# A change to a kernel

A Trainium2 kernel in Tile. Each change is traced through the code before it is run; then its result is given, and at the end why.

## The inputs

From the reference program:

~~~python
D_MODEL = 1024
BATCH = 1
SEQ = 512
DEPTH = 4
N_MIXERS = 4
EPS = 1e-6
CONV_WIDTH = 1024
CONV_K = 3
FOX_HEADS = 8
FOX_HEAD_DIM = 128
FOX_WIDTH = FOX_HEADS * FOX_HEAD_DIM
Q_BLOCK = 128
GDN_HEADS = 8
GDN_HEAD_DIM = 128
GDN_WIDTH = GDN_HEADS * GDN_HEAD_DIM
GDN_CONV_K = 4
GDN_CHUNK = 64
SWA_HEADS = 16
SWA_KV_HEADS = 4
SWA_GROUP = SWA_HEADS // SWA_KV_HEADS
SWA_HEAD_DIM = 64
SWA_WIDTH = SWA_HEADS * SWA_HEAD_DIM
SWA_KV_WIDTH = SWA_KV_HEADS * SWA_HEAD_DIM
WINDOW = 128
ROPE_THETA = 10000.0
N_CONV_LAYERS = (DEPTH + 3) // 4
N_FOX_LAYERS = (DEPTH + 2) // 4
N_GDN_LAYERS = (DEPTH + 1) // 4
N_SWA_LAYERS = DEPTH // 4
DEPTH_2 = 1
N_MEM = 256
SB_HEADS = 8
SB_HEAD_DIM = 64
SB_WIDTH = SB_HEADS * SB_HEAD_DIM
ML_HEADS = 4
ML_HEAD_DIM = 128
ML_WIDTH = ML_HEADS * ML_HEAD_DIM
ML_CONV = 4
ML_CHUNK = 128
XA_HEADS = 4
XA_HEAD_DIM = 128
XA_WIDTH = XA_HEADS * XA_HEAD_DIM
N_BRANCH = 3
D_FF = 2816
FF_CONV = 3
IN_TOTAL = sum(IN_SIZES)
_drawn_inputs = setup_inputs
def setup_inputs(seed=0):
    out = dict(first_inputs(seed))
    for name, value in second_inputs(seed + 1).items():
        if name != "x":
            out[name + "_2"] = value
    return out
def setup_inputs(seed=0):
    import zlib
    import numpy as np
    out = dict(_drawn_inputs(seed))
    spreads = {}
    factors = {'swa_sinks': 8.0,
     'g_mix_2': 4.313,
     'ml_conv_b_2': 64.0,
     'ml_b_i_2': 200.0,
     'ml_g_out_2': 34.358,
     'g_mem_2': 8.0,
     'xa_g_q_2': 8.0,
     'xa_g_k_2': 8.0,
     'g_ffn_2': 13.55,
     'ff_conv_b_2': 27.482}
    for name, (base, spread) in spreads.items():
        noise = np.random.default_rng([zlib.crc32(name.encode()), seed]).standard_normal(out[name].shape)
        drawn = base * np.exp(spread * noise) if base else spread * noise
        out[name] = __import__('jax').numpy.asarray(drawn.astype(out[name].dtype))
    for name, factor in factors.items():
        out[name] = (out[name] * factor).astype(out[name].dtype)
    return out
~~~

## The kernel

This version passes the check below. Parts that the changes do not touch are left out, as marked.

~~~python
import math
from collections import OrderedDict
from contextlib import ExitStack, contextmanager
import numpy as np
import concourse.bass as bass
from concourse import mybir
F32 = mybir.dt.float32
F32R = mybir.dt.float32r
BF16 = mybir.dt.bfloat16
I32 = mybir.dt.int32
AF = mybir.ActivationFunctionType
ALU = mybir.AluOpType
AX = mybir.AxisListType
PSUM = bass.MemoryType.PSUM
DRAM = bass.MemoryType.DRAM
P = 128
S = 512
D = 1024
NK = 8
NT = 4
EPS = 1e-6
NEG = -1e30
NW = 3
# ... lines 24 to 43 left out
def pack(inp):
# ... lines 45 to 73 left out
    blk = lambda at, n: fm_units(w[:, at:at + n], range(n // P))
    alt = lambda a, b: np.stack([a, b], axis=1).reshape(-1, P, 1024)
    gates = blk(4104, 3072)
# ... lines 77 to 122 left out
    off, parts, n = {}, [], 0
    for k, v in cols.items():
        off[k] = (n, v.shape[1])
        n += v.shape[1]
        parts.append(v)
# ... lines 128 to 130 left out
    inv = 10000.0 ** (-np.arange(32) / 32.0)
    cons = {
        "c": OrderedDict(
            ident=np.eye(P),
            ones=np.ones((P, P)),
            freq=np.tile(inv, (P, 1)),
        ),
        "c1": OrderedDict(caus=np.where(i[:, None] >= i[None, :], 0.0, NEG)),
        "c2": OrderedDict(
            half=(i[:, None] % 32 // 16) == (np.arange(32)[None, :] // 16),
            e16=(i[:, None] % 16) == np.arange(16)[None, :],
            strict=np.where(i[:, None] > i[None, :], 0.0, NEG),
            causT=np.where(i[:, None] <= i[None, :], 0.0, NEG),
        ),
        "c3": OrderedDict(band=np.where((rel >= 0) & (rel < P), 0.0, NEG)),
        "c4": OrderedDict(
            causT=np.where(i[:, None] <= i[None, :], 0.0, NEG),
            stri01=i[:, None] < i[None, :],
            striT=np.where(i[:, None] < i[None, :], 0.0, NEG),
            ntri=np.where(i[:, None] >= i[None, :], -1.0, 0.0),
        ),
# ... lines 152 to 160 stand in the diff
        n = 0
        for k, v in d.items():
            coff[k] = (grp, n, v.shape[1])
            n += v.shape[1]
        out[grp] = np.concatenate([np.asarray(v, np.float32) for v in d.values()], axis=1)
    out = OrderedDict((k, np.ascontiguousarray(v)) for k, v in out.items())
    return out, off, coff
class Stream:
    def __init__(self, kb, look=NW - 1):
        self.kb, self.look = kb, look
        self.plan, self.ready, self.pos, self.done = [], [], 0, 0
        self.slot, self.unit = 0, None
    def add(self, src, n, base=0):
        for i in range(n):
            self.plan.append(src if n == 1 else src[base + i])
    def fetch(self):
        kb, nc = self.kb, self.kb.nc
        i = self.done
        self.done += 1
        n = self.plan[i].shape[-1]
        raw = kb.wp.tile([P, 1024], F32, tag="raw", name=f"raw{i}", bufs=3)[:, :n]
        nc.sync.dma_start(raw, self.plan[i])
        hi = kb.wp.tile([P, 1024], F32R, tag="whi", name=f"whi{i}", bufs=NW)[:, :n]
        lo = kb.wp.tile([P, 1024], F32R, tag="wlo", name=f"wlo{i}", bufs=NW)[:, :n]
# ... lines 185 to 190 stand in the diff
        c = slice(self.slot % 8 * P, (self.slot % 8 + 1) * P)
        self.slot += 1
        return self.unit[0][:, c], self.unit[1][:, c]
    def next(self):
        while self.done < min(self.pos + 1 + self.look, len(self.plan)):
            self.fetch()
        r = self.ready[self.pos]
        self.ready[self.pos] = None
# ... lines 199 to 227 stand in the diff
        self.off, self.coff = off, coff
        pool = lambda *a, **k: ctx.enter_context(tc.tile_pool(*a, **k))
        self.cp = pool(name="cp", bufs=1)
        self.wp = pool(name="wp", bufs=4)
        self.ap = pool(name="ap", bufs=1)
        self.gs = pool(name="gs", bufs=2)
        self.pj = pool(name="pj", bufs=3, space=PSUM)
        self.uid = 0
        self.lp = self.sp = self.pa = self.stage = None
        self.stage = ("pa", 4)
        nc = self.nc
        a = aps["cols"]
        self.cols = self.cp.tile([P, a.shape[1]], F32, name="cols")
        nc.scalar.dma_start(self.cols, a)
        self.cons = {}
        self.load_cons("c", self.cp)
        self.ident = self.con("ident")
        self.ones = self.con("ones")
        self.nhalf = self.cp.tile([P, 16], F32, name="nhalf")
        nc.gpsimd.memset(self.nhalf, -0.5)
        self.W = Stream(self)
        self.dp = pool(name="dp", bufs=1, space=DRAM)
        self.identb = self.cp.tile([P, P], BF16, name="identb")
        nc.vector.tensor_copy(self.identb, self.ident)
    def load_cons(self, grp, pool):
        a = self.aps[grp]
        t = pool.tile([P, -(-a.shape[1] // 16) * 16], F32, name=f"cons_{grp}")[:, :a.shape[1]]
        self.nc.gpsimd.dma_start(t, a)
        self.cons[grp] = t
    def col(self, key, j=None):
        o, n = self.off[key]
        return self.cols[:, o:o + n] if j is None else self.cols[:, o + j:o + j + 1]
    def con(self, key):
        grp, o, n = self.coff[key]
        return self.cons[grp][:, o:o + n]
    def n(self, s):
        self.uid += 1
        return f"{s}{self.uid}"
    @contextmanager
    def scope(self, cons=None, banks=5):
        old = self.lp, self.sp, self.pa, self.stage
        with ExitStack() as c:
            self.stage = ("pa", banks)
            if banks:
                self.pa = c.enter_context(self.tc.tile_pool(name=self.n("pa"), bufs=banks, space=PSUM))
# ... lines 273 to 277 left out
        self.lp, self.sp, self.pa, self.stage = old
    def big(self, name, dt=F32, bufs=2, shape=None):
        shape = list(shape or [P, S])
        if len(shape) > 2 or shape[1] % 16 == 0:
            return self.lp.tile(shape, dt, tag=name, name=self.n(name), bufs=bufs)
        n = shape[1]
        return self.lp.tile([shape[0], -(-n // 16) * 16], dt, tag=name, name=self.n(name), bufs=bufs)[:, :n]
    def glob(self, name, dt=F32, bufs=1):
        return self.ap.tile([P, S], dt, tag=name, name=self.n(name), bufs=bufs)
    def small(self, shape, name, bufs=4, dt=F32):
        return self.sp.tile(shape, dt, tag=name, name=self.n(name), bufs=bufs)
    def acc(self, name="pj"):
        return self.pj.tile([P, S], F32, tag="pj", name=self.n(name))
    def att(self, name="pa"):
        tag, bufs = self.stage
        return self.pa.tile([P, S], F32, tag=tag, name=self.n(name), bufs=bufs)
    def mm3(self, out, a, b, start, stop):
        nc = self.nc
        (ah, al), (bh, bl) = a, b
        nc.tensor.matmul(out, ah, bh, start=start, stop=False)
        nc.tensor.matmul(out, ah, bl, start=False, stop=False)
        self.last = nc.tensor.matmul(out, al, bh, start=False, stop=stop)
    def split(self, src, name, scale=None, bufs=8, new=None):
        nc = self.nc
        new = new or self.big
        hi = new(name + "h", F32R, bufs)
        lo = new(name + "l", F32R, bufs)
# ... lines 305 to 312 left out
        wh, wl = self.W.next()
        ps = self.acc()
# ... lines 315 to 319 left out
        ps = self.acc()
# ... lines 321 to 324 left out
        ps = [self.acc() for _ in range(min(nt, 3))]
# ... lines 326 to 337 left out
        self.h, self.sq = [], None
# ... lines 339 to 350 left out
    def rstd_col(self, sq, n, scale=None, nt=NT):
        nc = self.nc
        ps = self.att("ms")
        for t in range(nt):
            nc.tensor.matmul(ps[:, t:t + 1], sq[:, t * P:(t + 1) * P], self.ones[:, 0:1], start=True, stop=True)
        m = self.gs.tile([P, NT], F32, tag="ms", name=self.n("ms"))
        if scale is None:
            nc.vector.tensor_scalar(m[:, :nt], ps[:, :nt], 1.0 / n, EPS, ALU.mult, ALU.add)
        else:
            nc.vector.tensor_mul(m, ps[:, :nt], scale)
            nc.vector.tensor_mul(m, m, scale)
            nc.vector.tensor_scalar(m, m, 1.0 / n, EPS, ALU.mult, ALU.add)
        rc = self.gs.tile([P, 16], F32, tag="rcol", name=self.n("rcol"), bufs=3)[:, :NT]
        nc.gpsimd.tensor_tensor(rc[:, :nt], m[:, :nt], self.nhalf[:, :nt], ALU.pow)
        return rc
    def col_bcast(self, rc, name):
        nc = self.nc
        dg = self.glob("sq")
        for t in range(NT):
            nc.vector.tensor_scalar_mul(dg[:, t * P:(t + 1) * P], self.ident, rc[:, t:t + 1])
        ps = self.att("bc")
        nc.tensor.matmul(ps, self.ones, dg, start=True, stop=True)
        b = self.glob(name)
        nc.scalar.copy(b, ps)
        return b
    def norm_end(self):
        self.rc = self.rstd_col(self.sq, D)
        self.rb = self.col_bcast(self.rc, "rb")
    def silu_z(self, bufs=3):
# ... lines 380 to 385 left out
    def silu_z_tanh(self, bufs=3):
# ... lines 387 to 394 left out
    def gate(self, y, z, col=None):
        nc = self.nc
        gg = self.big("gg", bufs=1)
        if col is None:
            nc.vector.tensor_mul(gg, y, z)
        else:
            nc.vector.scalar_tensor_tensor(gg, y, col, z, ALU.mult, ALU.mult)
        return self.split(gg, "g")
# ... lines 403 to 406 left out
    def out_proj(self, g, gain, scale=None):
# ... lines 408 to 430 left out
        rb = self.rb
        r2 = self.big("r2", bufs=1)
        nc.vector.tensor_mul(r2, rb, rb)
        us = [self.big(f"u{i}", bufs=1, shape=[P, S + 2]) for i in range(2)]
# ... lines 435 to 457 left out
        def get(r, bufs=2):
            b = self.big(name, bufs=bufs)
            nc.sync.dma_start(b, d[r:r + 1, :].to_broadcast([P, S]))
            return b
        return get
    def small_fm(self, n, h):
        hi, lo = self.W.next()
        ps = self.acc()
# ... lines 466 to 469 left out
    def fox_layer(self):
        nc = self.nc
        self.norm_end()
        h, rb, rc = self.h, self.rb, self.rc
        H = 8
# ... lines 475 to 495 left out
        for hd in range(H):
# ... lines 497 to 502 left out
            bias = ncb(hd)
# ... lines 504 to 535 left out
            ops = self.att("o")
# ... lines 537 to 551 left out
    def conv_taps(self, u, key, j, n, name="y", bias=None, bufs=2):
        nc = self.nc
        y = self.big(name, bufs=bufs)
        if bias is None:
            nc.vector.tensor_scalar_mul(y, u[:, 0:S], self.col(f"{key}0", j))
        else:
            nc.vector.tensor_scalar(y, u[:, 0:S], self.col(f"{key}0", j), bias, ALU.mult, ALU.add)
        for t in range(1, n):
            nc.vector.scalar_tensor_tensor(y, u[:, t:t + S], self.col(f"{key}{t}", j), y, ALU.mult, ALU.add)
        return y
    def t4(self, src, name, dst=None):
        ps = self.att(name)
        for t in range(NT):
            c = slice(t * P, (t + 1) * P)
            self.nc.tensor.transpose(ps[:, c], src[:, c], self.ident)
        return ps
    def sumsq4(self, ps, name, tmp="sqs"):
        nc = self.nc
        s = self.big(tmp, bufs=1)
        nc.scalar.activation(s, ps, AF.Square)
        r = self.small([P, NT], name)
        nc.vector.tensor_reduce(r, s.rearrange("p (t d) -> p t d", t=NT), AX.X, ALU.add)
        return r
    def rsqrt_small(self, r, scale, eps, name, n=NT):
        nc = self.nc
        m = self.small([P, n], name + "m")
        nc.vector.tensor_scalar(m, r, scale, eps, ALU.mult, ALU.add)
        o = self.small([P, n], name)
        nc.gpsimd.tensor_tensor(o, m, self.nhalf[:, :n], ALU.pow)
# ... lines 581 to 587 stand in the diff
        strict = self.con("strict").unsqueeze(1).to_broadcast([P, NT, P])
        causT = self.con("causT").unsqueeze(1).to_broadcast([P, NT, P])
# ... lines 590 to 704 stand in the diff
            for t in range(NT):
                c = blk[t]
# ... lines 707 to 823 stand in the diff
        nc.vector.tensor_add(d2, d1[:, :, 0], d1[:, :, 1])
        dd = self.dp.tile([P, NT * B], F32, name=self.n("dd"), tag="dd", bufs=2)
        nc.sync.dma_start(dd, d2.rearrange("p t b -> p (t b)"))
# ... lines 827 to 836 stand in the diff
            for a in (slice(0, 2), slice(2, 4)):
# ... lines 838 to 877 stand in the diff
                w = NT * s
                for lo, pair in rows:
                    for t in range(NT):
                        c = slice(t * s, (t + 1) * s)
# ... lines 882 to 896 stand in the diff
        nc = self.nc
        with ExitStack() as c:
            tp = c.enter_context(self.tc.tile_pool(name="rope", bufs=1))
            pi = tp.tile([P, NT], I32, name="pos_i")
            nc.gpsimd.dma_start(pi, self.aps["pos"])
# ... lines 902 to 904 left out
            for t in range(NT):
                nc.vector.tensor_scalar_mul(ang[:, t], self.con("freq"), pf[:, t:t + 1])
            c1, c2 = 6.28125, 0.0019350051879882812
            c3 = 2 * math.pi - c1 - c2
            big = 1.5 * 2.0 ** 23
            for name, quarter in (("sin", 0.0), ("cos", 0.25)):
                k = tp.tile([P, NT, 32], F32, name=f"k_{name}")
                r = self.cp.tile([P, NT, 32], F32, name=f"rope_{name}")
                nc.vector.tensor_scalar(k, ang, 1.0 / (2 * math.pi), quarter, ALU.mult, ALU.add)
                nc.vector.tensor_scalar_add(k, k, big)
                nc.vector.tensor_scalar_add(k, k, -big)
                nc.vector.scalar_tensor_tensor(r, k, -c1, ang, ALU.mult, ALU.add)
                nc.vector.scalar_tensor_tensor(r, k, -c2, r, ALU.mult, ALU.add)
                nc.vector.scalar_tensor_tensor(r, k, -c3, r, ALU.mult, ALU.add)
                if quarter:
                    nc.vector.tensor_scalar_add(r, r, math.pi / 2)
# ... lines 921 to 923 left out
    def swa_layer(self):
        nc = self.nc
        self.stage = ("s", 2)
        self.norm_end()
        h, rb, rc = self.h, self.rb, self.rc
        cr, sr = self.small([P, NT, 64], "cr", 1), self.small([P, NT, 64], "sr", 1)
        for t in range(NT):
            col = rc[:, t:t + 1]
# ... lines 932 to 935 left out
        def rope(ps, t, n, outs):
            p3 = ps.rearrange("p (n d) -> p n d", n=n)
            a, b = self.big("ra", F32, 1, [P, n, 64]), self.big("rb", F32, 1, [P, n, 64])
            bc = lambda v: v.unsqueeze(1).to_broadcast([P, n, v.shape[1]])
# ... lines 940 to 945 left out
        ps = self.tm(h)
# ... lines 947 to 953 left out
        kT, qT = [], []
# ... lines 955 to 1055 left out
        nc.scalar.activation(s, x, AF.Square, scale=self.col("nwf", m))
# ... lines 1057 to 1065 left out
        rc = self.gs.tile([P, 16], F32, tag="rcol", name=self.n("rcol"), bufs=3)[:, :NT]
        nc.vector.tensor_mul(rc, r1, r2)
        self.rc = rc
        self.rb = self.col_bcast(rc, "rb")
# ... lines 1070 to 1072 left out
        hi, lo = pool.tile([P, NK, 256], F32R, name="mem_hi"), pool.tile([P, NK, 256], F32R, name="mem_lo")
# ... lines 1074 to 1092 left out
        with self.scope(banks=2):
# ... lines 1094 to 1167 left out
        h, rb, rc = self.h, self.rb, self.rc
        out = []
        H = 4
# ... lines 1171 to 1283 left out
        h, rb, rc = self.h, self.rb, self.rc
# ... lines 1285 to 1388 left out
        us = [self.big(f"u{i}", F32, 1, [P, S + 2]) for i in range(3)]
# ... lines 1390 to 1406 left out
def build(tc, aps, off, coff, layers=range(6)):
    with ExitStack() as ctx:
        kb = KB(ctx, tc, aps, off, coff)
        nc = tc.nc
        W = kb.W
        plan = [[("w0", 0, 40)], [("w1", 0, 4), ("w1f", 0, 1), ("w1", 4, 36)], [("w2f", 0, 1), ("w2", 0, 40)], [("w3", 0, 28)],
                [("w4m", 0, 8), ("w4", 0, 4), ("w4f", 0, 1), ("w4", 4, 28), ("w5", 0, 44)], [("w6", 0, 66)]]
# ... lines 1414 to 1417 left out
        kb.x = [aps["xT"][k] for k in range(NK)]
# ... lines 1419 to 1428 left out
        for i in range(4):
            if i in layers:
                if i == 3:
                    kb.mp = ctx.enter_context(tc.tile_pool(name="mp", bufs=1))
# ... lines 1433 to 1436 left out
        if 4 in layers:
            if 3 not in layers:
                kb.mp = ctx.enter_context(tc.tile_pool(name="mp", bufs=1))
# ... lines 1440 to 1447 left out
def kernel(**inputs):
# ... lines 1449 to 1451 left out
    arrays, off, coff = pack(inputs)
    nc = _bacc.Bacc("TRN2", target_bir_lowering=False, num_devices=1)
    aps = {}
    for k, v in arrays.items():
        aps[k] = nc.dram_tensor(f"in_{k}_dram", v.shape, mybir.dt.from_np(v.dtype), kind="ExternalInput").ap()
    aps["out"] = nc.dram_tensor("out_0_dram", (NK, P, S), F32, kind="ExternalOutput").ap()
# ... lines 1458 to 1462 left out
~~~

## The check

Each version is built for the chip and then run in the instruction-level simulator with its race detector on. The run must end, and the outputs must be finite and agree with the reference within bounds. A version can fail by a data race, a semaphore race, a deadlock, NaN or inf, wrong values, a read of memory that it has not written, or a refusal by the build. The simulator fills memory that was never written with NaN and refuses most reads of bytes that still belong to an earlier tile. Tile gives a tile its slot at its first write; tiles of one tag take their slots in the order in which the code first writes them, while other ready work may be reordered; a deadlock over slots is found when the kernel is built.

## Change 1, to the kernel above

~~~diff
--- before.py
+++ after.py
@@ -152,9 +152,9 @@
     }
     for s in (16, 32, 64):
         a, b = i[:, None] // s, i[None, :] // s
-        cons["c2"].update({
-            f"bd{s}": a == b, f"odd{s}": a % 2 == 1, f"even{s}": a % 2 == 0,
-            f"off{s}": (a == b + 1) & (a % 2 == 1)})
+        cons["c2"].update({f"odd{s}": a % 2 == 1, f"even{s}": a % 2 == 0})
+        if s == 16:
+            cons["c2"].update(bd16=a == b, off16=(a == b + 1) & (a % 2 == 1))
     coff = {}
     cons["c4"] = OrderedDict((k + "4", v) for k, v in cons["c4"].items())
     for grp, d in cons.items():
@@ -185,6 +185,28 @@
         nc.scalar.copy(hi, raw)
         nc.vector.tensor_sub(lo, raw, hi.bitcast(F32))
         self.ready.append((hi, lo))
+    def load(self, i):
+        assert i == self.done
+        self.done += 1
+        n = self.plan[i].shape[-1]
+        raw = self.kb.wp.tile([P, 1024], F32, tag="raw", name=f"raw{i}", bufs=3)[:, :n]
+        self.kb.nc.sync.dma_start(raw, self.plan[i])
+        self.ready.append((raw, None))
+    def upper(self, i):
+        kb, (raw, _) = self.kb, self.ready[i]
+        hi = kb.wp.tile([P, 1024], F32R, tag="whi", name=f"whi{i}", bufs=NW)[:, :raw.shape[1]]
+        kb.nc.scalar.copy(hi, raw)
+        self.ready[i] = raw, hi
+    def lower(self, i):
+        kb, (raw, hi) = self.kb, self.ready[i]
+        lo = kb.wp.tile([P, 1024], F32R, tag="wlo", name=f"wlo{i}", bufs=NW)[:, :raw.shape[1]]
+        kb.nc.vector.tensor_sub(lo, raw, hi.bitcast(F32))
+        self.ready[i] = hi, lo
+    def take(self):
+        r = self.ready[self.pos]
+        self.ready[self.pos] = None
+        self.pos += 1
+        return r
     def tile(self):
         if self.slot % 8 == 0:
             self.unit = self.next()
@@ -199,29 +221,61 @@
         self.pos += 1
         return r
 class Weave:
-    def __init__(self):
-        self.t, self.chains = 0.0, []
-    def begin(self, chain):
-        self.chains.append([self.t, chain])
-        self.step(self.chains[-1])
-    def step(self, c):
-        r = next(c[1], None)
-        if r is None:
+    LATENCY = {"PE": 0.25, "ACT": 0.15, "DVE": 0.12, "POOL": 0.2}
+    def __init__(self, **banks):
+        self.now = 0.0
+        self.free_at = dict.fromkeys(self.LATENCY, 0.0)
+        self.banks = {k: [0.0] * n for k, n in banks.items()}
+        self.at, self.val = {}, {}
+        self.chains = []
+        self.busy = dict.fromkeys(self.LATENCY, 0.0)
+    def begin(self, chain, rank=1, filler=False):
+        c = [self.now, chain, None, rank, filler]
+        self.chains.append(c)
+        self.resume(c)
+    def resume(self, c):
+        self.now = c[0]
+        c[2] = next(c[1], None)
+        if c[2] is None:
             self.chains.remove(c)
-            return
-        self.t += r[0]
-        c[0] = self.t + r[1]
-    def run(self, filler, cost):
-        more = True
-        while more or self.chains:
-            c = min(self.chains, key=lambda c: c[0], default=None)
-            if c and c[0] <= self.t:
-                self.step(c)
-            elif more:
-                more = next(filler, self) is not self
-                self.t += cost if more else 0.0
+    def put(self, key, val=True):
+        self.at[key], self.val[key] = self.now, val
+    def release(self, bank):
+        self.banks[bank].append(self.now)
+    def start(self, c):
+        what = c[2]
+        if what[0] == "until":
+            return max([c[0]] + [self.at.get(k, math.inf) for k in what[1:]])
+        if what[0] == "sleep":
+            return c[0]
+        if what[0] == "take":
+            return max(c[0], min(self.banks[what[1]], default=math.inf))
+        t = max(c[0], self.free_at[what[0]])
+        if len(what) > 2:
+            t = max(t, min(self.banks[what[2]], default=math.inf))
+        return t + 0.35 if c[4] else t
+    def run(self):
+        while self.chains:
+            c = min(self.chains, key=lambda c: (self.start(c) if c[2][0] in ("until", "sleep", "take") else max(self.start(c), self.free_at[c[2][0]]), c[3]))
+            t = self.start(c)
+            assert t < math.inf, [(c[2], c[0]) for c in self.chains]
+            what = c[2]
+            if what[0] == "until":
+                c[0] = t
+            elif what[0] == "sleep":
+                c[0] = t + what[1]
+            elif what[0] == "take":
+                self.banks[what[1]].remove(min(self.banks[what[1]]))
+                c[0] = t
             else:
-                self.t = c[0]
+                t -= 0.35 if c[4] else 0.0
+                if len(what) > 2:
+                    self.banks[what[2]].remove(min(self.banks[what[2]]))
+                end = t + what[1]
+                self.free_at[what[0]] = end
+                self.busy[what[0]] += what[1]
+                c[0] = end + (0.0 if c[4] else self.LATENCY[what[0]])
+            self.resume(c)
 class KB:
     def __init__(self, ctx, tc, aps, off, coff):
         self.ctx, self.tc, self.nc, self.aps = ctx, tc, tc.nc, aps
@@ -581,7 +635,7 @@
         return o
     def gdn_layer(self):
         nc = self.nc
-        h = self.h
+        h, W = self.h, self.W
         H, NZ = 8, 2
         blk = [slice(t * P, (t + 1) * P) for t in range(NT)]
         v4 = lambda a: a.rearrange("p (t d) -> p t d", t=NT)
@@ -590,115 +644,160 @@
         us = [self.big(f"u{i}", bufs=1, shape=[P, S + 3]) for i in range(2)]
         for u in us:
             nc.gpsimd.memset(u[:, 0:3], 0.0)
-        weave = Weave()
-        done, g = {}, [None] * H
-        turn = [0]
+        wv = self.weave = Weave(pj=3, pa=2, pb=1, po=1, pc=1, inv=1, w=NW - (W.done - W.pos), raw=3, u=2, z=2, heads=2, y0=3, y1=3, y2=3, d=3)
+        g = [None] * H
+        uq = list(us)
         def bank(tag, bufs, name):
             self.stage = (tag, bufs)
             return self.att(name)
         def t4(src, tag, bufs, name):
             self.stage = (tag, bufs)
             return self.t4(src, name)
-        def until(*keys):
-            while any(k not in done for k in keys):
-                yield 0, 0.7
         def norm():
-            yield 0, 2.0
-            self.stage = ("pa", 2)
-            self.rc = self.rstd_col(self.sq, D)
-            yield 0.9, 3.2
-            self.stage = ("pa", 2)
-            self.rb = self.col_bcast(self.rc, "rb")
-            done["rb"] = True
+            yield "sleep", 1.5
+            yield "PE", 0.95, "pa"
+            ps = bank("pa", 2, "ms")
+            for t in range(NT):
+                nc.tensor.matmul(ps[:, t:t + 1], self.sq[:, blk[t]], self.ones[:, 0:1], start=True, stop=True)
+            yield "DVE", 0.15
+            m = self.gs.tile([P, NT], F32, tag="ms", name=self.n("ms"))
+            nc.vector.tensor_scalar(m, ps[:, :NT], 1.0 / D, EPS, ALU.mult, ALU.add)
+            wv.release("pa")
+            yield "POOL", 1.2
+            rc = self.gs.tile([P, 16], F32, tag="rcol", name=self.n("rcol"), bufs=3)[:, :NT]
+            nc.gpsimd.tensor_tensor(rc, m, self.nhalf[:, :NT], ALU.pow)
+            self.rc = rc
+            yield "DVE", 0.8
+            dg = self.glob("sq")
+            for t in range(NT):
+                nc.vector.tensor_scalar_mul(dg[:, blk[t]], self.ident, rc[:, t:t + 1])
+            yield "PE", 0.95, "pa"
+            ps = bank("pa", 2, "bc")
+            nc.tensor.matmul(ps, self.ones, dg, start=True, stop=True)
+            yield "ACT", 0.6
+            self.rb = self.glob("rb")
+            nc.scalar.copy(self.rb, ps)
+            wv.release("pa")
+            wv.put("rb")
         def rates(bps):
-            yield from until("rb")
+            yield "until", "rb"
+            yield "DVE", 0.7
             rows = self.big("E", shape=[40, S])
             xb = self.big("E")
             nc.vector.tensor_mul(xb[:40], bps[:40], self.rb[:40])
+            wv.release("pj")
             nc.gpsimd.memset(rows, 0.0)
-            nc.scalar.activation(rows[:8], xb[:8], AF.Tanh, scale=0.5)
-            nc.vector.tensor_scalar(rows[:8], rows[:8], 0.5, 0.5, ALU.mult, ALU.add)
             A = slice(32, 40)
             nc.vector.tensor_scalar_add(xb[A], xb[A], self.col("gdt")[A])
-            la, lb = self.big("Gb"), xb
+            yield "ACT", 5.5
+            nc.scalar.activation(rows[:8], xb[:8], AF.Tanh, scale=0.5)
+            la, lb = self.big("Gb", bufs=3), xb
             nc.scalar.activation(la[A], xb[A], AF.Abs)
             nc.scalar.preload_act_table_set("natural_log_exp_and_others")
             nc.scalar.activation(la[A], la[A], AF.Exp, scale=-1.0)
             nc.scalar.activation(la[A], la[A], AF.Ln, bias=1.0)
             ea = self.small([P, 1], "ea")
             nc.scalar.activation(ea[A], self.col("gal")[A], AF.Exp)
+            yield "DVE", 4.0
+            nc.vector.tensor_scalar(rows[:8], rows[:8], 0.5, 0.5, ALU.mult, ALU.add)
             nc.vector.tensor_scalar_max(lb[A], xb[A], 0.0)
             nc.vector.tensor_add(lb[A], lb[A], la[A])
             nc.vector.tensor_scalar(lb[A], lb[A], ea[A], -1.0, ALU.mult, ALU.mult)
             for t in range(NT):
                 nc.vector.tensor_tensor_scan(rows[A, blk[t]], self.ones[A], lb[A, blk[t]], 0.0, ALU.mult, ALU.add)
             self.Gb = self.bcast_rows(rows[A], H, "Gb")
-            yield 0, 9.0
+            wv.put("Gb")
+            yield "PE", 0.35, "pa"
             gps = bank("pa", 2, "gc")
             for t in range(NT):
                 nc.tensor.transpose(gps[:, t * 40:(t + 1) * 40], rows[:, blk[t]], self.ident[:40, :40])
+            yield "DVE", 0.7
             gc = self.small([P, NT, 40], "cols", 1)
             nc.vector.tensor_copy(gc, gps[:, :NT * 40].rearrange("p (t c) -> p t c", t=NT))
+            wv.release("pa")
             ng = self.small([P, NT, H], "ng", 1)
             nc.vector.tensor_scalar_mul(ng, gc[:, :, 32:40], -1.0)
             nb = self.small([P, NT, H], "nb", 1)
             nc.vector.tensor_scalar_mul(nb, gc[:, :, 0:8], -1.0)
+            yield "ACT", 0.2
             nbe = self.small([P, NT, H], "nbe", 1)
             nc.scalar.activation(nbe, gc[:, :, 32:40], AF.Exp)
+            yield "DVE", 0.15
             nc.vector.tensor_mul(nbe, nbe, nb)
-            done["rates"] = gc, ng, nb, nbe
-            yield 0.3, 0
+            wv.put("rates", (gc, ng, nb, nbe))
         def conv_silu(ps, i, hd):
-            u = us[turn[0] % 2]
-            turn[0] += 1
+            yield "until", "rb"
+            yield "take", f"y{i}"
+            yield "DVE", 0.65, "u"
+            u = uq.pop(0)
             nc.vector.tensor_mul(u[:, 3:], ps, self.rb)
-            y = self.conv_taps(u, "gw", i * 8 + hd, 4, f"y{i}", bufs=3)
+            wv.release("pj")
+            key = "gw"
+            j = i * 8 + hd
+            y = self.big(f"y{i}", bufs=3)
+            yield "DVE", 0.5
+            nc.vector.tensor_scalar_mul(y, u[:, 0:S], self.col(f"{key}0", j))
+            for t in range(1, 4):
+                yield "DVE", 0.76
+                nc.vector.scalar_tensor_tensor(y, u[:, t:t + S], self.col(f"{key}{t}", j), y, ALU.mult, ALU.add)
+            yield "ACT", 0.6
             nc.scalar.activation(y, y, AF.Silu)
-            return y, u[:, 3:]
+            return y, u
+        def give(u):
+            uq.append(u)
+            wv.release("u")
         def keys(ps, hd):
-            yield from until("rates")
-            gc, ng, nb, nbe = done["rates"]
-            kT, sq = conv_silu(ps, 1, hd)
-            G = self.Gb(hd, 2)
-            dc, dT = self.big("dc", bufs=3), self.big("dT", bufs=3)
-            nc.gpsimd.tensor_sub(v4(dc), strict, v4(G))
-            nc.gpsimd.tensor_add(v4(dT), causT, v4(G))
-            kd = self.small([P, NT], "kd")
-            nc.vector.tensor_add(kd, v4(G)[:, :, P - 1], ng[:, :, hd])
-            nc.scalar.activation(kd, kd, AF.Exp)
-            for t in range(NT):
-                nc.scalar.activation(dc[:, blk[t]], dc[:, blk[t]], AF.Exp, bias=gc[:, t, 32 + hd:33 + hd])
-                nc.scalar.activation(dT[:, blk[t]], dT[:, blk[t]], AF.Exp, bias=ng[:, t, hd:hd + 1])
-            nc.scalar.activation(G, G, AF.Exp)
-            eg = self.small([P, NT], "eg")
-            nc.gpsimd.tensor_copy(eg, v4(G)[:, :, P - 1])
-            yield 0, 6.5
+            kT, u = yield from conv_silu(ps, 1, hd)
+            sq = u[:, 3:]
+            yield "take", "heads"
+            yield "PE", 0.5, "pa"
             kps = t4(kT, "pa", 2, "kt")
             ssk = self.small([P, NT], "ssk", 2)
+            yield "ACT", 0.6
             nc.scalar.activation(sq, kps, AF.Square)
+            yield "DVE", 0.65
             nc.vector.tensor_reduce(ssk, v4(sq), AX.X, ALU.add)
-            rk = self.rsqrt_small(ssk, 1.0, EPS, "rk")
+            give(u)
+            yield "DVE", 0.1
+            m = self.small([P, NT], "rkm")
+            nc.vector.tensor_scalar(m, ssk, 1.0, EPS, ALU.mult, ALU.add)
+            yield "POOL", 1.2
+            rk = self.small([P, NT], "rk")
+            nc.gpsimd.tensor_tensor(rk, m, self.nhalf[:, :NT], ALU.pow)
+            yield "ACT", 1.2
             kn = kT
             for t in range(NT):
                 nc.scalar.activation(kn[:, blk[t]], kps[:, blk[t]], AF.Copy, scale=rk[:, t:t + 1])
-            yield 0.45, 6.0
+            wv.release("pa")
+            yield "PE", 0.5, "pa"
             kps = t4(kn, "pa", 2, "knt")
+            yield "ACT", 0.6
             knT = self.big("knT", bufs=3)
             nc.scalar.copy(knT, kps)
-            done["k", hd] = knT, dT, G
-            yield 0.45, 1.5
+            wv.release("pa")
+            wv.put(("k", hd), knT)
+            yield "until", ("d", hd), "rates"
+            gc, ng, nb, nbe = wv.val["rates"]
+            dc, dT, kd, eg, G = wv.val["d", hd]
+            yield "PE", 0.95, "pa"
             kk = bank("pa", 2, "kk")
             for t in range(NT):
                 nc.tensor.matmul(kk[:, blk[t]], knT[:, blk[t]], knT[:, blk[t]], start=True, stop=True)
+            yield "DVE", 1.1
             for t in range(NT):
                 nc.vector.scalar_tensor_tensor(dc[:, blk[t]], kk[:, blk[t]], nb[:, t, hd:hd + 1], dc[:, blk[t]], ALU.mult, ALU.mult)
-            X = self.block_inverses(dc)
-            nc.gpsimd.tensor_mul(v4(kn)[:, :NT - 1], v4(kn)[:, :NT - 1], kd[:, :NT - 1].unsqueeze(2).to_broadcast([P, NT - 1, P]))
-            yield 0.9, 21.0
+            wv.release("pa")
+            yield "take", "inv"
+            X = yield from self.block_inverses(dc)
+            yield "ACT", 0.9
+            for t in range(NT - 1):
+                nc.scalar.activation(kn[:, blk[t]], kn[:, blk[t]], AF.Copy, scale=kd[:, t:t + 1])
             E = yield from self.unit_inverse_T(dc, X)
-            yield from until(("v", hd), ("q", hd))
-            bv = done["v", hd]
-            At, qd, e2 = done["q", hd]
+            wv.release("inv")
+            yield "until", ("v", hd), ("q", hd)
+            bv = wv.val["v", hd]
+            At, qd, e2 = wv.val["q", hd]
+            yield "take", "po"
             ops = bank("po", 1, "o")
             so = self.small([P, NT], "sso", 2)
             Sx = None
@@ -707,117 +806,218 @@
                 if t == 0:
                     rr = bv[:, c]
                 else:
+                    yield "PE", 0.25, "pc"
                     ks = bank("pc", 1, "ks")
                     nc.tensor.matmul(ks[:, :P], knT[:, c], Sx, start=True, stop=True)
+                    yield "DVE", 0.3
                     rr = self.small([P, P], "r", 2)
                     nc.vector.scalar_tensor_tensor(rr, ks[:, :P], nbe[:, t, hd:hd + 1], bv[:, c], ALU.mult, ALU.add)
-                    nc.tensor.matmul(ops[:, c], qd[:, c], Sx, start=True, stop=False)
-                    yield 0.45, 1.2
+                    wv.release("pc")
+                yield "PE", 0.25, "pc"
                 vn_ps = bank("pc", 1, "vn")
                 nc.tensor.matmul(vn_ps[:, :P], E[:, c], rr, start=True, stop=True)
+                yield "ACT", 0.3
                 vn = self.small([P, P], "vn", 2)
                 nc.scalar.copy(vn, vn_ps[:, :P])
-                yield 0.22, 1.2
+                wv.release("pc")
                 if t < NT - 1:
+                    yield "PE", 0.25, "pc"
                     ds_ps = bank("pc", 1, "ds")
                     nc.tensor.matmul(ds_ps[:, :P], kn[:, c], vn, start=True, stop=True)
+                yield "PE", 0.25 if t == 0 else 0.5
+                if t > 0:
+                    nc.tensor.matmul(ops[:, c], qd[:, c], Sx, start=True, stop=False)
+                nc.tensor.matmul(ops[:, c], At[:, c], vn, start=t == 0, stop=True)
+                if t < NT - 1:
                     Sn = self.small([P, P], "S", 2)
                     if t == 0:
+                        yield "ACT", 0.3
                         nc.scalar.copy(Sn, ds_ps[:, :P])
                     else:
+                        yield "DVE", 0.3
                         nc.vector.scalar_tensor_tensor(Sn, Sx, eg[:, t:t + 1], ds_ps[:, :P], ALU.mult, ALU.add)
+                    wv.release("pc")
                     Sx = Sn
-                nc.tensor.matmul(ops[:, c], At[:, c], vn, start=t == 0, stop=True)
-                jk = self.small([P, P], "jk", 1)
-                nc.scalar.activation(jk, ops[:, c], AF.Square, accum_out=so[:, t:t + 1])
-                if t < NT - 1:
-                    yield 0.45, 1.2
+                wv.begin(squares(ops, so, c, t), 2)
+            yield "sleep", 0.5
+            yield "DVE", 0.1
             m = self.small([P, NT], "rom", 2)
             nc.vector.scalar_tensor_tensor(m, so, 1.0 / P, e2, ALU.mult, ALU.add)
+            yield "POOL", 1.2
             ro = self.small([P, NT], "ro", 2)
             nc.gpsimd.tensor_tensor(ro, m, self.nhalf[:, :NT], ALU.pow)
+            yield "ACT", 1.2
             on = self.big("on", bufs=1)
             for t in range(NT):
                 nc.scalar.activation(on[:, blk[t]], ops[:, blk[t]], AF.Copy, scale=ro[:, t:t + 1])
-            yield 0.25, 5.0
+            wv.release("po")
+            for b in ("heads", "d", "y0", "y1", "y2"):
+                wv.release(b)
+            yield "PE", 0.5, "pc"
             ot = t4(on, "pc", 1, "ot")
             if hd < H - NZ:
-                g[hd] = self.gate(ot, done["z", hd], self.col("gon"))
+                yield "until", ("z", hd)
+                yield from gated(ot, wv.val["z", hd], hd, self.col("gon"))
+                wv.release("pc")
+                wv.release("z")
             else:
+                yield "ACT", 0.6
                 o = self.big("o", bufs=NZ)
                 nc.scalar.activation(o, ot, AF.Copy, scale=self.col("gon"))
-                done["o", hd] = o
-            yield 0.45, 0
+                wv.release("pc")
+                wv.put(("o", hd), o)
+        def gated(y, z, hd, col=None):
+            yield "DVE", 0.7
+            gg = self.big("gg", bufs=1)
+            if col is None:
+                nc.vector.tensor_mul(gg, y, z)
+            else:
+                nc.vector.scalar_tensor_tensor(gg, y, col, z, ALU.mult, ALU.mult)
+            yield "ACT", 0.6
+            hi, lo = self.big("gh", F32R, 8), self.big("gl", F32R, 8)
+            nc.scalar.copy(hi, gg)
+            yield "DVE", 0.65
+            nc.vector.tensor_sub(lo, gg, hi.bitcast(F32))
+            g[hd] = hi, lo
+        def squares(ops, so, c, t):
+            yield "ACT", 0.4
+            jk = self.small([P, P], "jk", 1)
+            nc.scalar.activation(jk, ops[:, c], AF.Square, accum_out=so[:, t:t + 1])
+        def decays(hd):
+            yield "until", "rates"
+            yield "take", "d"
+            gc, ng, nb, nbe = wv.val["rates"]
+            G = self.Gb(hd, 3)
+            dc, dT = self.big("dc", bufs=3), self.big("dT", bufs=3)
+            yield "sleep", 2.5
+            yield "POOL", 1.3
+            nc.gpsimd.tensor_sub(v4(dc), strict, v4(G))
+            yield "POOL", 1.3
+            nc.gpsimd.tensor_add(v4(dT), causT, v4(G))
+            yield "DVE", 0.1
+            kd = self.small([P, NT], "kd")
+            nc.vector.tensor_add(kd, v4(G)[:, :, P - 1], ng[:, :, hd])
+            yield "ACT", 3.4
+            nc.scalar.activation(kd, kd, AF.Exp)
+            for t in range(NT):
+                nc.scalar.activation(dc[:, blk[t]], dc[:, blk[t]], AF.Exp, bias=gc[:, t, 32 + hd:33 + hd])
+                nc.scalar.activation(dT[:, blk[t]], dT[:, blk[t]], AF.Exp, bias=ng[:, t, hd:hd + 1])
+            nc.scalar.activation(G, G, AF.Exp)
+            yield "POOL", 0.4
+            eg = self.small([P, NT], "eg")
+            nc.gpsimd.tensor_copy(eg, v4(G)[:, :, P - 1])
+            wv.put(("d", hd), (dc, dT, kd, eg, G))
         def values(ps, hd):
-            yield from until("rates")
-            gc = done["rates"][0]
-            vT, _ = conv_silu(ps, 2, hd)
-            yield 0, 6.0
+            vT, u = yield from conv_silu(ps, 2, hd)
+            give(u)
+            yield "until", "rates"
+            gc = wv.val["rates"][0]
+            yield "PE", 0.5, "pa"
             vps = t4(vT, "pa", 2, "vt")
+            yield "ACT", 1.2
             for t in range(NT):
                 nc.scalar.activation(vT[:, blk[t]], vps[:, blk[t]], AF.Copy, scale=gc[:, t, hd:hd + 1])
-            done["v", hd] = vT
-            yield 0.45, 0
+            wv.release("pa")
+            wv.put(("v", hd), vT)
         def queries(ps, hd):
-            yield from until("rates")
-            qT, sq = conv_silu(ps, 0, hd)
+            qT, u = yield from conv_silu(ps, 0, hd)
+            sq = u[:, 3:]
+            yield "ACT", 0.6
             nc.scalar.activation(sq, qT, AF.Square)
-            yield 0, 6.5
-            yield from until(("k", hd))
-            knT, dT, G = done["k", hd]
+            yield "PE", 0.95, "pa"
+            ps = bank("pa", 2, "ss")
+            for t in range(NT):
+                nc.tensor.matmul(ps[:, t:t + 1], sq[:, blk[t]], self.ones[:, 0:1], start=True, stop=True)
+            give(u)
+            yield "DVE", 0.15
+            e2 = self.small([P, NT], "e2")
+            nc.vector.tensor_scalar(e2, ps[:, :NT], P * EPS, P * EPS * EPS, ALU.mult, ALU.add)
+            wv.release("pa")
+            yield "until", ("k", hd), ("d", hd)
+            knT = wv.val["k", hd]
+            dc, dT, kd, eg, G = wv.val["d", hd]
+            yield "PE", 0.95, "pa"
             kq = bank("pa", 2, "kq")
             for t in range(NT):
                 nc.tensor.matmul(kq[:, blk[t]], knT[:, blk[t]], qT[:, blk[t]], start=True, stop=True)
+            yield "DVE", 0.65
             At = dT
             nc.vector.tensor_mul(At, kq, dT)
-            ps = bank("pa", 2, "ss")
-            for t in range(NT):
-                nc.tensor.matmul(ps[:, t:t + 1], sq[:, blk[t]], self.ones[:, 0:1], start=True, stop=True)
-            e2 = self.small([P, NT], "e2")
-            nc.vector.tensor_scalar(e2, ps[:, :NT], P * EPS, P * EPS * EPS, ALU.mult, ALU.add)
+            wv.release("pa")
+            yield "POOL", 1.3
             nc.gpsimd.tensor_mul(qT, qT, G)
-            done["q", hd] = At, qT, e2
-            yield 1.8, 0
+            wv.put(("q", hd), (At, qT, e2))
         def gates(ps, hd):
-            yield from until("rb")
+            yield "until", "rb"
+            yield "take", "z"
+            yield "DVE", 0.65
             z = self.big("z", bufs=2)
             nc.vector.tensor_mul(z, ps, self.rb)
+            wv.release("pj")
+            yield "ACT", 0.6
             nc.scalar.activation(z, z, AF.Silu)
-            done["z", hd] = z
+            wv.put(("z", hd), z)
             if hd >= H - NZ:
-                yield from until(("o", hd))
-                g[hd] = self.gate(done["o", hd], z)
+                yield "until", ("o", hd)
+                yield from gated(wv.val["o", hd], z, hd)
+                wv.release("z")
+        todo = [(f, hd) for hd in range(H) for f in ((keys, values, queries, gates) if hd < H - NZ else (keys, values, queries))]
+        todo += [(gates, hd) for hd in range(H - NZ, H)]
+        first = W.pos
+        def weights():
+            for i in range(W.done, first + len(todo) + 1 + 2):
+                yield "take", "raw"
+                W.load(i)
+                wv.begin(halves(i), 1)
+        def halves(i):
+            yield "sleep", 4.0
+            n = W.plan[i].shape[-1] / 1024
+            yield "ACT", 0.1 + 0.9 * n, "w"
+            W.upper(i)
+            yield "DVE", 0.1 + 1.06 * n
+            W.lower(i)
+            wv.release("raw")
+            wv.put(("w", i))
         def projections():
-            hi, lo = self.W.next()
-            ps = self.acc()
-            for k in range(NK):
-                c = slice(k * 40, (k + 1) * 40)
-                self.mm3(ps[:40, :], (hi[:, c], lo[:, c]), h[k], k == 0, k == NK - 1)
-                yield
-            weave.begin(rates(ps))
-            last = [(gates, hd) for hd in range(H - NZ, H)]
-            todo = [(f, hd) for hd in range(H) for f in ((keys, values, queries, gates) if hd < H - NZ else (keys, values, queries))]
-            for f, hd in todo + last:
-                wh, wl = self.W.next()
+            for n, (f, hd) in enumerate([(rates, None)] + todo):
+                i = first + n
+                if i >= loaded:
+                    yield "until", ("w", i)
+                wh, wl = W.take()
+                m = 40 if f is rates else P
+                yield "take", "pj"
                 ps = self.acc()
                 for k in range(NK):
-                    c = slice(k * P, (k + 1) * P)
-                    self.mm3(ps, (wh[:, c], wl[:, c]), h[k], k == 0, k == NK - 1)
-                    yield
-                weave.begin(f(ps, hd))
-        with self.tc.manual_schedule(engines={mybir.EngineType.PE}):
-            weave.begin(norm())
-            weave.run(projections(), 0.69)
+                    yield "PE", 0.70
+                    c = slice(k * m, (k + 1) * m)
+                    self.mm3(ps[:m, :], (wh[:, c], wl[:, c]), h[k], k == 0, k == NK - 1)
+                wv.release("w")
+                if f is rates:
+                    wv.begin(rates(ps), 0)
+                else:
+                    if f is keys:
+                        wv.begin(decays(hd), 2)
+                    wv.begin(f(ps, hd), 1)
+        loaded = W.done
+        E = mybir.EngineType
+        with self.tc.manual_schedule(engines={E.PE, E.Activation, E.DVE, E.Pool, E.SP}):
+            wv.begin(weights(), 1)
+            wv.begin(norm(), 0)
+            wv.begin(projections(), 3, True)
+            wv.run()
+        print("weave: gdn", round(wv.now, 1), {k: round(v, 1) for k, v in wv.busy.items()})
         self.stage = ("pa", 2)
         self.out_proj(g, "nw3")
     def block_inverses(self, N):
         nc = self.nc
         B = 16
         v4 = lambda a: a.rearrange("p (t d) -> p t d", t=NT)
+        yield "ACT", 1.0
         d1 = self.small([P, NT, 2, B], "d1", 1)
         for r in range(4):
             c = slice(32 * r, 32 * r + 32)
             nc.scalar.copy(d1[c].rearrange("p t a b -> p t (a b)"), v4(N)[c, :, c])
+        yield "DVE", 0.4
         half = self.con("half").rearrange("p (a b) -> p a b", a=2).unsqueeze(1).to_broadcast([P, NT, 2, B])
         nc.vector.tensor_mul(d1, d1, half)
         d2 = self.small([P, NT, B], "d2", 2)
@@ -827,10 +1027,13 @@
         lb = self.small([P, B, NT, B], "lb", 1)
         src = dd.rearrange("(b i) f -> b (i f)", i=B).unsqueeze(1).to_broadcast([P // B, B, B * NT * B])
         nc.sync.dma_start(lb.rearrange("p i t j -> p (i t j)"), src)
+        yield "POOL", 0.4
         X = self.small([P, NT, B], "X", 2)
         nc.gpsimd.tensor_copy(X, self.con("e16").unsqueeze(1).to_broadcast([P, NT, B]))
         tmp = self.small([P, NT, B], "tmp", 2)
+        yield "sleep", 5.0
         for j in range(B - 1):
+            yield "DVE", 0.47
             n = B - 1 - j
             for a in (slice(0, 2), slice(2, 4)):
                 nc.vector.tensor_mul(tmp[:, a, :n], lb[:, j + 1:, a, j].rearrange("p i t -> p t i"), X[:, a, j:j + 1].to_broadcast([P, 2, n]))
@@ -838,40 +1041,51 @@
                 nc.vector.tensor_add(X[:, a, j + 1:], X[:, a, j + 1:], tmp[:, a, :n])
         return X
     def unit_inverse_T(self, N, X):
-        nc = self.nc
+        nc, wv = self.nc, self.weave
+        v4 = lambda a: a.rearrange("p (t d) -> p t d", t=NT)
         def bank(name):
             self.stage = ("pb", 1)
             return self.att(name)
-        v4 = lambda a: a.rearrange("p (t d) -> p t d", t=NT)
+        yield "POOL", 1.1
         off = self.small([P, S], "off", 1)
         nc.gpsimd.tensor_mul(v4(off), v4(N), self.con("off16").unsqueeze(1).to_broadcast([P, NT, P]))
         for s in (16, 32, 64):
             X2 = self.big("E", shape=[P, NT, P]) if s == 64 else self.small([P, NT, 2 * s], f"X{2 * s}", 1)
-            nc.gpsimd.tensor_scalar_mul(X2[:, :, :s], X, self.con(f"even{s}"))
             if s == 16:
+                yield "DVE", 0.65
                 full = self.small([P, S], "full", 1)
                 nb = P // s
                 nc.vector.tensor_mul(full.rearrange("p (t b i) -> p t b i", t=NT, i=s), X.unsqueeze(2).to_broadcast([P, NT, nb, s]),
                                      self.con(f"bd{s}").rearrange("p (b i) -> p b i", i=s).unsqueeze(1).to_broadcast([P, NT, nb, s]))
+                yield "PE", 0.5, "pb"
                 self.stage = ("pb", 1)
                 ps = self.t4(full, "Dt")
+                yield "ACT", 0.6
                 Dm = self.small([P, S], "Dm", 1)
                 nc.scalar.copy(Dm, ps)
-                yield 0.45, 1.2
+                wv.release("pb")
+                yield "PE", 0.95, "pb"
                 zp = bank("z")
                 z = self.small([P, NT * s], "zt", 1)
                 for t in range(NT):
                     nc.tensor.matmul(zp[:, t * s:(t + 1) * s], off[:, t * P:(t + 1) * P], X[:, t], start=True, stop=True)
+                yield "ACT", 0.25
                 nc.scalar.copy(z, zp[:, :NT * s])
-                yield 0.9, 1.0
+                wv.release("pb")
+                yield "ACT", 0.3
+                nc.scalar.activation(X2[:, :, :s], X, AF.Copy, scale=self.con(f"even{s}"))
+                yield "PE", 0.95, "pb"
                 ep = bank("e")
                 for t in range(NT):
                     nc.tensor.matmul(ep[:, t * s:(t + 1) * s], Dm[:, t * P:(t + 1) * P], z[:, t * s:(t + 1) * s], start=True, stop=True)
+                yield "DVE", 0.25
                 ev = ep[:, :NT * s].rearrange("p (t c) -> p t c", t=NT)
                 nc.vector.scalar_tensor_tensor(X2[:, :, s:], X, self.con(f"odd{s}"), ev, ALU.mult, ALU.add)
-                yield 0.9, 2.0
+                wv.release("pb")
             else:
+                yield "ACT", 0.35
                 nc.scalar.activation(X2[:, :, s:], X, AF.Copy, scale=self.con(f"odd{s}"))
+                yield "PE", 1.3 if s == 32 else 1.1, "pb"
                 dz = bank("dz")
                 Dz = self.small([P, S], "Dm", 1)
                 rows = [(slice(r, r + s), slice(r, r + 2 * s)) for r in range(0, P, 2 * s)]
@@ -882,15 +1096,21 @@
                         nc.tensor.matmul(dz[lo, c], X[pair, t], self.ident[pair, lo], start=True, stop=True)
                         c = slice(w + t * s, w + (t + 1) * s)
                         nc.tensor.matmul(dz[lo, c], N[pair, t * P + lo.start:t * P + lo.stop], X2[pair, t, s:], start=True, stop=True)
+                yield "ACT", 0.3 * len(rows) + 0.2
+                for lo, pair in rows:
                     nc.scalar.copy(Dz[lo, :2 * w], dz[lo, :2 * w])
-                yield 1.2, 1.2
+                wv.release("pb")
+                yield "PE", 0.8, "pb"
                 ep = bank("e")
                 for lo, pair in rows:
                     for t in range(NT):
                         c = slice(t * s, (t + 1) * s)
                         nc.tensor.matmul(ep[lo, c], Dz[lo, c], Dz[lo, w + t * s:w + (t + 1) * s], start=True, stop=True)
+                yield "ACT", 0.3 * len(rows) + 0.4
+                nc.scalar.activation(X2[:, :, :s], X, AF.Copy, scale=self.con(f"even{s}"))
+                for lo, pair in rows:
                     nc.scalar.copy(X2[lo, :, s:], ep[lo, :w].rearrange("p (t c) -> p t c", t=NT))
-                yield 0.7, 2.0
+                wv.release("pb")
             X = X2
         return X.rearrange("p t c -> p (t c)")
     def rope_tables(self):
~~~

### Trace

1. The hunks in order.
 - `pack`: `bd` and `off` masks remain only for s = 16; `odd`/`even` remain for 16, 32, 64.
 - `Stream`: `load`, `upper`, `lower`, `take` split `fetch`; tags `raw` (3), `whi` and `wlo` (NW = 3).
 - `Weave`: a modelled schedule with engine times, token counts, ranks and keys.
 - `gdn_layer`: norm, rates, conv, keys, decays, values, queries, gates, `squares` and `gated` become chains; `Gb` goes to 3 buffers; the manual schedule now covers PE, Activation, DVE, Pool and SP.
 - `block_inverses`, `unit_inverse_T`: yields added, and the `even` product moves from Pool to ACT and later in the order.

2. Constants. Are removed masks still read? `bd{s}` is read under `if s == 16`, and `off16` is the only off mask read. `a % 2 == 1` has shape [128, 1], which suits the ACT per-partition `scale`. Offsets are formed afterwards from `v.shape[1]`. Closed.

3. What a yield means. `run` picks the least start time, removes tokens, sets `c[0]`, then `resume` emits the code up to the next yield. Emission order is therefore the order of picks. A consumer is sure to be emitted after its producer if both lie in one chain, if its chain is begun after the producer's code, or if `until` joins them through `put`. A modelled time is no dependency.

4. Weights. After an earlier `next`, `done - pos` = 2, so w = 3 - 2 = 1. `todo` has 6*4 + 2*3 + 2 = 32 entries, 33 with rates. Loads stop at first + 35, leaving two units ahead, as `next` expects. Projection i ≥ `loaded` waits for `("w", i)`, put after `lower`. Does a raw slot return early? `wv.release("raw")` follows both readers. The w token returns after the eighth `mm3`. The rates unit uses m = 40 and `ps[:40]`. Closed.

5. PSUM. Tokens pj 3, pa 2, pb 1, po 1, pc 1 match the bufs given and total 8 banks. In keys, `kps` is released after the four scaled copies, and `kk` after the four products. In the scan the `ds` bank stays held over the At matmuls and is released after `Sn`. In column t ≥ 1 the `qd` matmul (start) and the At matmul (stop) lie in one segment, so no other start falls inside the group. The Trainium skill's PSUM page says a `first_mm` clears bits over the bank, not data; finished columns keep their values.

6. SBUF rings. dc, dT and `Gb` have 3 slots against d = 3; `la` is also of tag Gb, but its last read is in rates before `put("rates")`. y0, y1 and y2 have 3 slots, returned by keys after `on`, when kn, qT and vT have had all readers emitted except none outstanding on those tags. knT has 3 slots and heads = 2. `E` has 2 slots: rows and xb are finished before any head's s = 64 tile, and at most two heads hold one. d1, lb, off, full, Dm, zt, X32 and X64 sit under inv = 1. Closed.

7. `u` tiles. Is `uq.pop(0)` ever on an empty list? The u token is taken in the yield directly before it, and `give` appends before releasing. keys(2) may hold one u while waiting for heads, leaving one for others; keys(3) first waits for y1 and holds no u. Heads 0 and 1 can finish, since their values, queries and gates are projected earlier. Model deadlock is not found.

8. Inverse. At s = 32 and 64 the dz matmuls read `X2[pair, t, s:]`, written by the `odd` activation just before. `X2[:, :, :s]` is now written after dz; its first reader is the next pass at s = 32, and at s = 64 the `vn` matmul that reads `E`. At s = 16 both halves are written before the next pass. Each dz row block is copied after all matmuls. Closed.

9. `gated`. `gg` has one buffer, with yields between its write and the DVE `lo` subtraction. Could a second `gg` write enter DVE before the first subtraction? For heads 0 to 5 the pc token is held throughout. gates(6) and gates(7) have no shared token, but `("o", 7)` follows a scan under po that starts only after head 6's `on`. That scan of four steps is longer than the roughly 2 us of `gated`. Closed as unlikely, though not by a key.

10. `squares`. The scan does `wv.begin(squares(ops, so, c, t), 2)` and the child yields `"ACT", 0.4` before it writes `so[:, t:t + 1]`. Then keys runs `yield "sleep", 0.5`, `yield "DVE", 0.1`, and reads all four columns of `so` in `scalar_tensor_tensor(m, so, ...)`. Which line joins them? `squares` puts no key and keys has no `until` for it. Only 0.5 of model time stands between.

11. The picks by hand, t = 3. Let the PE segment end with latency at T. squares(3) has start max(T, free ACT), rank 2. The DVE segment has start max(T + 0.5, free DVE). With ACT free at T, squares is emitted first and all is well. With ACT busy until T + 1.5 and DVE free, the DVE pick at T + 0.5 wins, and `m` is emitted while `so[:, 3]` has no writer.

12. Can ACT be busy that long? The last `vn` copy ends at about T - 0.9 when nothing waits. After it ACT may start `decays` (3.4), scaled copies (1.2), a weight `upper` (1.0) or a Silu (0.6). Among equal starts the rank-1 chains precede squares. Per head the ACT charges sum to about 26 against about 37 on PE, so ACT is busy roughly two thirds of the time, and eight heads each meet this point. A gap above 0.5, less any DVE delay, in at least one head is likely but not certain without running the whole model.

13. Consequence when it happens. `sso` has two slots. The tile got its slot at squares(0), but column 3 is unwritten for this tile: for heads after 0 and 1 it still carries an earlier head's bytes. A dependency tracker sees the read before the write in the stream, so the later `accum_out` becomes a write after a read, not its producer. The read is of bytes not written for this tile. Columns 0 to 2 have more time and are less exposed.

14. Remaining. `e2` reaches keys through `("q", hd)`; `kd` and `eg` through `("d", hd)`; `rb`, `rates` and `z` through keys; `vn`, `Sn` and `rr` lie in one chain. Only `so` lacks a join.

15. Weighing. Every cross-chain value but `so` is guarded. The exposed read depends on the modelled ACT backlog at eight points. The forecast is a read of an unwritten column, with a real chance that each 0.5 wait happens to suffice.

Verdict before the run: it reads memory that it has not written, or goes out of bounds (chance of passing: 45 in 100).

### Result

The version passed the check.

## Why change 1 passed

A near version deadlocked:

~~~text
DeadlockException: Deadlock detected!
Tile x1230_7803 (needed by I-7804, InstDMACopy from kernel.py::459) is waiting for a slot of tag 'x' of pool 'ap' (bufs=3); all of that tag's slots are held by x1212_7675, x1218_7717, x1224_7760.
Tile y1834_5770 (needed by I-5783, InstTensorScalarPtr from kernel.py::738) is waiting for a slot of tag 'y1' of pool 'lp557' (bufs=3); all of that tag's slots are held by y1630_4530, y1701_4956, y1777_5387.
Tile raw108_5802 (needed by I-5803, InstDMACopy from kernel.py::193) is waiting for a slot of tag 'raw' of pool 'wp' (bufs=3); all of that tag's slots are held by raw105_5521, raw106_5586, raw107_5682.
[cut]
~~~

From that version to this one:

~~~diff
--- before.py
+++ after.py
@@ -645,5 +645,5 @@
         for u in us:
             nc.gpsimd.memset(u[:, 0:3], 0.0)
-        wv = self.weave = Weave(pj=3, pa=2, pb=1, po=1, pc=1, inv=1, w=NW - (W.done - W.pos), raw=3, u=2, z=2, heads=2)
+        wv = self.weave = Weave(pj=3, pa=2, pb=1, po=1, pc=1, inv=1, w=NW - (W.done - W.pos), raw=3, u=2, z=2, heads=2, y0=3, y1=3, y2=3, d=3)
         g = [None] * H
         uq = list(us)
@@ -728,4 +728,5 @@
         def conv_silu(ps, i, hd):
             yield "until", "rb"
+            yield "take", f"y{i}"
             yield "DVE", 0.65, "u"
             u = uq.pop(0)
@@ -851,5 +852,6 @@
                 nc.scalar.activation(on[:, blk[t]], ops[:, blk[t]], AF.Copy, scale=ro[:, t:t + 1])
             wv.release("po")
-            wv.release("heads")
+            for b in ("heads", "d", "y0", "y1", "y2"):
+                wv.release(b)
             yield "PE", 0.5, "pc"
             ot = t4(on, "pc", 1, "ot")
@@ -884,4 +886,5 @@
         def decays(hd):
             yield "until", "rates"
+            yield "take", "d"
             gc, ng, nb, nbe = wv.val["rates"]
             G = self.Gb(hd, 3)
~~~

In the near version `conv_silu` could reserve a `u` and write `y1` while three earlier `y1` tiles were live. The message shows this: `y1834` "is waiting for a slot of tag 'y1'", held by `y1630`, `y1701` and `y1777`. DVE was already under `manual_schedule`, so the fourth write was fixed in the DVE order. Likely it stood ahead of DVE work of an older head, such as `rr`, that had to run before that head's `y1` could be freed. The waits on `raw` and `x` are likely knock-on; the message is cut.

This version adds `yield "take", f"y{i}"` before the write, with `y0=3, y1=3, y2=3`. The tokens return in `for b in ("heads", "d", "y0", "y1", "y2")`, after the `on` copies. By then the `ds`, `qd` and `rr` instructions that read `kn`, `qT` and `vT` of that head are emitted. A fourth `y1` therefore follows the readers of the first. The new wait cannot starve the model: gates(2) and two chains of head 3 may hold all three `pj` tokens, but head 0's projections come earlier in `todo`. `d` guards `dc`, `dT` and `G` alike, though the message names none of them.

The rule comes from the message and the stated tile behaviour: the emitted order of one engine must let a slot's readers go before its next writer.

On a chip. No chip run of this version is shown, and a pass in the simulator leaves that open.

The trace in hindsight. Steps 12 and 15 went wrong, and with them the verdict. Step 10 rightly saw that no key joins `wv.begin(squares(ops, so, c, t), 2)` to the read of `so`. Step 12 then turned an ACT load of two thirds into "likely" in at least one head, without following a single pick. Average load does not show that a segment occupies ACT at that instant. The printed `start`, costs and ranks fix the order, and playing the picks through would have settled it. The pass implies that the four writes came in time in each head; what holds them is model timing, not a line. Reversing them was not run.

Of the sums of step 12, the one for ACT holds (the printed costs give about 25.7 for a head with four projections) and the one for PE is a little low (about 38). Step 9 likewise closed `gg` for gates(6) and gates(7) by model time. Step 6 named the y rings and their tokens correctly; the near version shows what those tokens hold off.

To carry over. When a change fixes engine order by a modelled schedule, check that each ring's token is taken before the write and returned only after its last reader is emitted. Where a join rests on modelled time alone, play out the picks instead of judging by average load.
